# A change to a kernel

A Trainium2 kernel in Tile. Each change is traced through the code before it is run; then its result is given, and at the end why.

## The inputs

From the reference program:

~~~python
D_MODEL = 2048
BATCH = 1
SEQ = 256
DEPTH = 1
GLA_HEADS = 4
GLA_DK = D_MODEL // 8
GLA_DV = D_MODEL // 4
GLA_KEY_W = GLA_HEADS * GLA_DK
GLA_VAL_W = GLA_HEADS * GLA_DV
GLA_GATE_RANK = 16
GLA_GATE_TAU = 16.0
GLA_CHUNK = 64
CONV_CH = D_MODEL
CONV_WIDTH = 31
FFN_HIDDEN = (8 * D_MODEL + 3 * 256 - 1) // (3 * 256) * 256
RMS_EPS = 1e-6
LN_EPS = 1e-5
IN_SPLITS = (GLA_KEY_W, GLA_KEY_W, GLA_VAL_W, GLA_VAL_W, GLA_GATE_RANK, 2 * CONV_CH, 2 * D_MODEL)
IN_W = sum(IN_SPLITS)
kernel_name = 'hybrid_gla_conformer_conv_gated_merge'
_drawn_inputs = setup_inputs
def setup_inputs(seed: int = 0) -> dict:
    key = jax.random.key(seed)
    ks = jax.random.split(key, 19)
    L = DEPTH
    def nrm(k, shape, scale):
        return jax.random.normal(k, shape, jnp.float32) * scale
    return {
        'x': nrm(ks[0], (BATCH, SEQ, D_MODEL), 1.0),
        'norm_mix': 1.0 + nrm(ks[1], (L, D_MODEL), 0.02),
        'w_in': nrm(ks[2], (L, D_MODEL, IN_W), D_MODEL ** -0.5),
        'w_alpha2': nrm(ks[3], (L, GLA_GATE_RANK, GLA_KEY_W), GLA_GATE_RANK ** -0.5),
        'b_alpha2': nrm(ks[4], (L, GLA_KEY_W), 0.02),
        'gla_norm': 1.0 + nrm(ks[5], (L, GLA_VAL_W), 0.02),
        'w_o_gla': nrm(ks[6], (L, GLA_VAL_W, D_MODEL), GLA_VAL_W ** -0.5),
        'conv_w': nrm(ks[7], (L, CONV_WIDTH, CONV_CH), CONV_WIDTH ** -0.5),
        'conv_b': nrm(ks[8], (L, CONV_CH), 0.02),
        'conv_norm_g': 1.0 + nrm(ks[9], (L, CONV_CH), 0.02),
        'conv_norm_b': nrm(ks[10], (L, CONV_CH), 0.02),
        'w_pw2': nrm(ks[11], (L, CONV_CH, D_MODEL), CONV_CH ** -0.5),
        'b_pw2': nrm(ks[12], (L, D_MODEL), 0.02),
        'w_out': nrm(ks[13], (L, D_MODEL, D_MODEL), D_MODEL ** -0.5),
        'norm_ffn': 1.0 + nrm(ks[14], (L, D_MODEL), 0.02),
        'w_gate': nrm(ks[15], (L, D_MODEL, FFN_HIDDEN), D_MODEL ** -0.5),
        'w_up': nrm(ks[16], (L, D_MODEL, FFN_HIDDEN), D_MODEL ** -0.5),
        'w_down': nrm(ks[17], (L, FFN_HIDDEN, D_MODEL), FFN_HIDDEN ** -0.5),
        'norm_final': 1.0 + nrm(ks[18], (D_MODEL,), 0.02),
    }
def setup_inputs(seed=0):
    import zlib
    import numpy as np
    out = dict(_drawn_inputs(seed))
    spreads = {}
    factors = {'norm_mix': 3.376,
     'b_alpha2': 8.0,
     'gla_norm': 8.0,
     'conv_b': 16.455,
     'conv_norm_g': 56.408,
     'conv_norm_b': 62.876,
     'b_pw2': 42.136,
     'norm_ffn': 11.474,
     'norm_final': 8.073}
    for name, (base, spread) in spreads.items():
        noise = np.random.default_rng([zlib.crc32(name.encode()), seed]).standard_normal(out[name].shape)
        drawn = base * np.exp(spread * noise) if base else spread * noise
        out[name] = __import__('jax').numpy.asarray(drawn.astype(out[name].dtype))
    for name, factor in factors.items():
        out[name] = (out[name] * factor).astype(out[name].dtype)
    return out
~~~

## The kernel

This version passes the check below.

~~~python
from contextlib import ExitStack, nullcontext
from collections import deque
import concourse.bass as bass
from concourse import mybir
from concourse.masks import make_identity
from concourse._compat import with_exitstack
F32 = mybir.dt.float32
F32R = mybir.dt.float32r
AF = mybir.ActivationFunctionType
ALU = mybir.AluOpType
P = 128
T = 256
D = 2048
KT = D // P
HID = 5632
HT = HID // P
CW = 31
H = 4
NB = 512
Q0, K0, V0, R0, A0, U0, G0, GA0, GB0 = 0, 1024, 2048, 4096, 6144, 6160, 8208, 10256, 12304
P_MIX, P_CB, P_LG, P_LB, P_PB, P_GN, P_NF, P_BA = [i * 16 for i in range(8)]
LOOK = 4
RAW = 3
NA = 44
NPERS = 16
NF = 38
NX = 6
SEVEN = (3, 7)
NS = 8
WARM = 10
BUD, BG, BO = 1.22, 0.95, 1.05
@with_exitstack
def trunk(ctx: ExitStack, tc, xT, par, convw, ws, wal2, nfin, out):
    nc = tc.nc
    cpool = ctx.enter_context(tc.tile_pool(name="cpool", bufs=1))
    pers = ctx.enter_context(tc.tile_pool(name="pers", bufs=NPERS))
    wpool = ctx.enter_context(tc.tile_pool(name="wpool", bufs=LOOK + 1))
    dpool = ctx.enter_context(tc.tile_pool(name="dpool", bufs=1, space=bass.MemoryType.DRAM))
    mx = ExitStack()
    apool = mx.enter_context(tc.tile_pool(name="apool", bufs=NA, reuse_waits="tile"))
    tpool = mx.enter_context(tc.tile_pool(name="tpool", bufs=8, reuse_waits="tile"))
    ffn = {}
    pacc = ctx.enter_context(tc.tile_pool(name="pacc", bufs=8, space=bass.MemoryType.PSUM))
    uid = [0]
    def nm(s):
        uid[0] += 1
        return f"{s}_{uid[0]}"
    def atile(shape, dt=F32, s="a"):
        if ffn:
            return ffn["f"].tile(shape, dt, tag="f", name=nm(s))
        return apool.tile(shape, dt, tag="a", name=nm(s))
    def ttile(s="t"):
        if ffn:
            return atile([P, T], F32, s)
        return tpool.tile([P, T], F32, tag="t", name=nm(s))
    def ptile(dt=F32, s="p"):
        return pers.tile([P, NB], dt, tag="p", name=nm(s))
    def misc(shape=(P, 512)):
        return pacc.tile(list(shape), F32, tag="acc", name=nm("m"))
    v, sc, pe = nc.vector, nc.scalar, nc.tensor
    pr = cpool.tile([P, 8 * 16], F32, tag="pr", name="pr")
    nc.scalar.dma_start(pr, par)
    ones = cpool.tile([P, P], F32, tag="ones", name="ones")
    v.memset(ones, 1.0 / D)
    onesh = cpool.tile([P, P], F32, tag="onesh", name="onesh")
    v.memset(onesh, 1.0 / 512)
    eps6 = cpool.tile([P, 1], F32, tag="eps6", name="eps6")
    v.memset(eps6, 1e-6)
    eps5 = cpool.tile([P, 1], F32, tag="eps5", name="eps5")
    v.memset(eps5, 1e-5)
    ident = cpool.tile([P, P], F32, tag="ident", name="ident")
    make_identity(nc, ident)
    warm = misc()
    for i in range(WARM):
        pe.matmul(warm[:, 0:P], lhsT=ones, rhs=ones, start=True, stop=True)
    cw = cpool.tile([P, KT, CW], F32, tag="cw", name="cw")
    wa = []
    alr = cpool.tile([16, T], F32, tag="alr", name="alr")
    rstd = cpool.tile([P, T], F32, tag="rstd", name="rstd")
    dummy = cpool.tile([P, 1], F32, tag="dummy", name="dummy")
    ss = cpool.tile([P, 2, 5], F32, tag="ss", name="ss")
    def pcol(off, i):
        return pr[:, off + i:off + i + 1]
    def split(dst, src):
        sc.copy(dst[:, 0:T], src)
        v.tensor_tensor(dst[:, T:2 * T], src, dst[:, 0:T].bitcast(F32), op=ALU.subtract)
    tick = [0]
    order = {}
    done = set()
    class Work:
        def __init__(self):
            self.steps, self.last = deque(), 0
        def add(self, cost, fn, delay=0):
            self.steps.append((cost, fn, delay))
        def mark(self, name):
            self.add(0.0, lambda: done.add(name))
        def ready(self):
            return self.steps and self.last + self.steps[0][2] <= tick[0]
        def step(self):
            cost, fn, _ = self.steps.popleft()
            with ExitStack() as es:
                for e in "vp":
                    if e in order:
                        es.enter_context(tc.issue_after(order[e]))
                fn()
            self.last = tick[0]
            return cost
        def drain(self, name):
            while name not in done:
                self.step()
    conv_w_, gla_w_ = Work(), Work()
    credit = [0.0]
    def pump(amount):
        tick[0] += 1
        credit[0] = min(credit[0] + amount, 3.0)
        while credit[0] > 0 and (gla_w_.ready() or conv_w_.ready()):
            q = gla_w_ if gla_w_.ready() else conv_w_
            credit[0] -= q.step()
    blocks = []
    def add_block(width, nk, form, xs, evac, before=None, budget=BUD):
        blocks.append(dict(width=width, nk=nk, form=form, xs=xs, evac=evac,
                           before=before, budget=budget))
    loads = []
    staged = {}
    nload = [0]
    raws = {}
    def load_next():
        i = nload[0]
        if i >= len(loads):
            half_ahead()
            return
        nload[0] += 1
        g, e, n, k, kp, width = loads[i]
        first = i < len(blocks[0]["chunks"])
        if 0 < i and first:
            x_load(k, kp)
        if first or e == 0:
            size = n if first else 2 * n
            raw = (atile([P, NB], s="raw") if kp == 1 else
                   wpool.tile([P, 4 * NB], F32, tag="raw", name=nm("raw"), bufs=RAW))
            with tc.issue_after(order["s"]) if "s" in order else nullcontext():
                d = nc.sync.dma_start(raw[:, 0:size], ws[g, :, e:e + size])
            raws["t"] = raw
            if i == 0:
                order["s"] = d.ins
        r0 = 0 if first else e
        r = raws["t"][:, r0:r0 + n]
        if i == 0:
            x_load(k, kp)
        hi, lo = (wpool.tile([P, kp, width], F32R, tag=t, name=nm(t)) for t in ("hi", "lo"))
        fl = lambda t: t.rearrange("p k n -> p (k n)")
        order["a"] = sc.copy(fl(hi), r).ins
        gs = [x_gain(j) for j in range(k, k + kp)] if first else []
        order["v"] = v.tensor_tensor(fl(lo), r, fl(hi).bitcast(F32), op=ALU.subtract).ins
        for x in gs:
            XU.append(atile([P, 2 * T], F32R, "xu"))
            with tc.issue_after(order["a"]), tc.issue_after(order["v"]):
                split(XU[-1], x)
        staged[i] = (hi, lo)
    def run_blocks():
        group = 0
        for b in blocks:
            b["first"] = len(loads)
            kp = 2 * NB // b["width"]
            b["chunks"] = [(k, kp) for k in range(0, b["nk"], kp)]
            if b is blocks[0]:
                b["chunks"] = [(k, 1) for k in range(NS)] + b["chunks"][NS // 2:]
            for k, kp in b["chunks"]:
                at = k * b["width"]
                loads.append((group + at // (4 * NB), at % (4 * NB), kp * b["width"], k, kp, b["width"]))
            group += b["nk"] * b["width"] // (4 * NB)
        for b in blocks:
            if b["before"]:
                b["before"]()
            nch = len(b["chunks"])
            nt = b["width"] // P if b["form"] != "A" else 2
            acc = {}
            def part(c, n):
                hi, lo = staged[b["first"] + c]
                if c == 0:
                    acc[n] = pacc.tile([P, NB], F32, tag="acc", name=nm("acc"))
                a = acc[n]
                k0, kp = b["chunks"][c]
                for kk in range(kp):
                    k = k0 + kk
                    st, en = k == 0, k == b["nk"] - 1
                    x = b["xs"]()[k]
                    if b["form"] == "A":
                        xh, xl = x[n] if isinstance(x, list) else (
                            x[:, i * T + n * P:i * T + (n + 1) * P] for i in range(2))
                        pe.matmul(a, lhsT=xh, rhs=hi[:, kk, :], start=st, stop=False)
                        pe.matmul(a, lhsT=xh, rhs=lo[:, kk, :], start=False, stop=False)
                        last = pe.matmul(a, lhsT=xl, rhs=hi[:, kk, :], start=False, stop=en)
                    else:
                        xh, xl = x[:, 0:T], x[:, T:2 * T]
                        wh = hi[:, kk, n * P:(n + 1) * P]
                        wl = lo[:, kk, n * P:(n + 1) * P]
                        if b["form"] == "M":
                            pe.matmul(a, lhsT=wh, rhs=x, start=st, stop=False)
                            last = pe.matmul(a[:, T:2 * T], lhsT=wl, rhs=xh, start=False, stop=en)
                        else:
                            a1 = a[:, 0:T]
                            pe.matmul(a1, lhsT=wh, rhs=xh, start=st, stop=False)
                            pe.matmul(a1, lhsT=wh, rhs=xl, start=False, stop=False)
                            last = pe.matmul(a1, lhsT=wl, rhs=xh, start=False, stop=en)
                order["p"] = last.ins
                if c == nch - 1:
                    b["evac"](n, acc.pop(n))
            for c in range(nch):
                while nload[0] + halves[0] <= b["first"] + c + LOOK:
                    load_next()
                for n in range(nt):
                    part(c, n)
                del staged[b["first"] + c]
                pump(b["budget"])
    def merged_sum(a, bias=None):
        t1 = ttile("ms")
        if bias is None:
            sc.copy(t1, a[:, 0:T])
        else:
            sc.activation(t1, a[:, 0:T], AF.Identity, bias=bias)
        t2 = ttile("mt")
        v.tensor_tensor(t2, a[:, T:2 * T], t1, op=ALU.add)
        return t2
    def rms_bcast(dst, acc_t, mat, eps):
        m = misc()
        pe.matmul(m[:, 0:T], lhsT=mat, rhs=acc_t, start=True, stop=True)
        s = ttile("rs")
        sc.activation(s, m[:, 0:T], AF.Sqrt, bias=eps)
        v.reciprocal(dst, s)
    xp = []
    XU = []
    X = []
    ssum = []
    def x_load(k0, kp):
        if k0 % 2 == 0:
            xp.append(atile([P, 2, T], s="x"))
        with tc.issue_after(order["s"]):
            d = nc.sync.dma_start(xp[-1][:, k0 % 2:k0 % 2 + kp, :], xT[:, k0:k0 + kp, :])
        order["s"] = d.ins
    def x_gain(k):
        g = ttile("xg")
        v.tensor_scalar(g, xp[k // 2][:, k % 2, :], pcol(P_MIX, k), None, op0=ALU.mult)
        return g
    def x_sq(i):
        def f():
            q = atile([P, 2, T], s="sq")
            sc.activation(q, xp[i], AF.Square)
            if ssum:
                o = atile([P, 2, T], s="ssum")
                v.tensor_tensor(o, ssum[-1], q, op=ALU.add)
                ssum.append(o)
            else:
                ssum.append(q)
        return f
    def x_fold():
        f = ttile("sf")
        v.tensor_tensor(f, ssum[-1][:, 0, :], ssum[-1][:, 1, :], op=ALU.add)
        ssum.append(f)
    def x_norm():
        for i in range(8):
            conv_w_.add(0.6, x_sq(i))
        conv_w_.add(0.4, x_fold)
        conv_w_.add(1.7, lambda: rms_bcast(rstd, ssum[-1], ones, eps6), 1)
        conv_w_.mark("rstd")
        with tc.issue_after(order["s"]):
            nc.sync.dma_start(cw, convw)
        for i in range(2):
            wa.append(atile([16, NB], s="wa"))
            nc.sync.dma_start(wa[i], wal2[:, i * NB:(i + 1) * NB])
        for k in range(KT):
            conv_w_.add(0.7, x_scaled(k))
        conv_w_.mark("x")
    def x_scaled(k):
        def f():
            s = ptile(F32R, "xs")
            t = ttile("xn")
            v.scalar_tensor_tensor(t, in0=xp[k // 2][:, k % 2, :], scalar=pcol(P_MIX, k), in1=rstd,
                                   op0=ALU.mult, op1=ALU.mult)
            split(s, t)
            X.append(s)
        return f
    U = {}
    YC = {}
    US = {}
    def u_tile(i):
        if i // 2 not in U:
            U[i // 2] = atile([P, 2, T], s="u")
        return U[i // 2][:, i % 2, :]
    NU = 2
    def val_evac(blk):
        def f(n, a):
            u = u_tile(4 * blk + n)
            sc.copy(u, a[:, 0:T])
            v.tensor_tensor(u, a[:, T:2 * T], u, op=ALU.add)
        return f
    def gate_evac(blk):
        def f(n, a):
            i = 4 * blk + n
            if blk == 0 and n == 0:
                conv_w_.drain("rstd")
            t = merged_sum(a)
            s = ttile("sg")
            if blk < NU:
                v.tensor_tensor(s, t, rstd, op=ALU.mult)
                sc.activation(s, s, AF.Sigmoid)
                v.tensor_tensor(s, s, rstd, op=ALU.mult)
            else:
                sc.activation(s, t, AF.Sigmoid)
            v.tensor_tensor(u_tile(i), u_tile(i), s, op=ALU.mult)
            if n % 2:
                conv(i // 2)
        return f
    def conv(p):
        def first(j):
            def f():
                if j == 0:
                    YC[p] = atile([P, 2, T], s="yc")
                i = 2 * p + j
                sc.activation(YC[p][:, j, :], u_tile(i), AF.Identity,
                              scale=cw[:, i, CW - 1:CW], bias=pcol(P_CB, i))
            return f
        def tap(d, j):
            def f():
                i = 2 * p + j
                y = YC[p][:, j, :]
                v.scalar_tensor_tensor(y[:, d:T], in0=u_tile(i)[:, 0:T - d],
                                       scalar=cw[:, i, CW - 1 - d:CW - d], in1=y[:, d:T],
                                       op0=ALU.mult, op1=ALU.add)
            return f
        conv_w_.add(0.0, first(0))
        conv_w_.add(0.0, first(1))
        for d in range(1, CW):
            for j in range(2):
                conv_w_.add(0.37, tap(d, j))
    def layernorm():
        tmp = {}
        mu = cpool.tile([P, T], F32, tag="mu", name="mu")
        rs = cpool.tile([P, T], F32, tag="lnrs", name="lnrs")
        def addup(src, i):
            def f():
                if i == 0:
                    return
                o = atile([P, 2, T], s="ls")
                v.tensor_tensor(o, tmp["s"] if i > 1 else src(0), src(i), op=ALU.add)
                tmp["s"] = o
            return f
        def fold():
            o = ttile("lf")
            v.tensor_tensor(o, tmp["s"][:, 0, :], tmp["s"][:, 1, :], op=ALU.add)
            tmp["f"] = o
        for i in range(8):
            conv_w_.add(0.6, addup(lambda j: YC[j], i))
        conv_w_.add(0.35, fold)
        def mean():
            m = misc()
            pe.matmul(m[:, 0:T], lhsT=ones, rhs=tmp["f"], start=True, stop=True)
            sc.copy(mu, m[:, 0:T])
        conv_w_.add(0, mean, 2)
        def center(i):
            def f():
                v.tensor_tensor(YC[i], YC[i], mu.unsqueeze(1).broadcast_to([P, 2, T]), op=ALU.subtract)
                q = atile([P, 2, T], s="lq")
                sc.activation(q, YC[i], AF.Square)
                tmp[i] = q
            return f
        for i in range(8):
            conv_w_.add(0.6, center(i))
            conv_w_.add(0.6, addup(lambda j: tmp[j], i))
        conv_w_.add(0.35, fold)
        conv_w_.add(1.7, lambda: rms_bcast(rs, tmp["f"], ones, eps5), 2)
        def scale(i):
            def f():
                v.tensor_tensor(YC[i], YC[i], rs.unsqueeze(1).broadcast_to([P, 2, T]), op=ALU.mult)
                for j in range(2):
                    t = 2 * i + j
                    s = ttile("us")
                    sc.activation(s, YC[i][:, j, :], AF.Silu, scale=pcol(P_LG, t), bias=pcol(P_LB, t))
                    US[t] = atile([P, 2 * T], F32R, "us")
                    split(US[t], s)
            return f
        for i in range(8):
            conv_w_.add(1.3, scale(i))
        conv_w_.mark("conv")
    QK = {}
    VT = {}
    SR = {}
    OG = {}
    def qk_evac(which, blk):
        def f_(n, a):
            h, j = (4 * blk + n) // 2, n % 2
            if j == 0:
                QK[which, h] = atile([P, 2, T], s=which)
            d = QK[which, h][:, j, :]
            f = 1.0 / 16 if which == "q" else 1.0
            sc.activation(d, a[:, 0:T], AF.Copy, scale=f)
            v.scalar_tensor_tensor(d, in0=a[:, T:2 * T], scalar=f, in1=d, op0=ALU.mult, op1=ALU.add)
        return f_
    def v_evac(h):
        def f(n, a):
            VT[h, n] = atile([P, NB], s="v")
            sc.copy(VT[h, n], a)
        return f
    def alr_evac(n, a):
        sc.copy(alr, a[0:16, 0:T])
    def pair_evac(store, fn, s, after=None):
        def mk(blk):
            def f(n, a):
                i = 4 * blk + n
                if i % 2 == 0:
                    store[i // 2] = atile([P, 2, T], s=s)
                sc.activation(store[i // 2][:, i % 2, :], merged_sum(a), fn)
                if after and n == 3:
                    after(blk)
            return f
        return mk
    ST = [dict() for _ in range(H)]
    def c4(t):
        return t.rearrange("p j (c s) -> p (j c) s", s=64)
    def gla_att(h):
        st = ST[h]
        def z():
            m = misc()
            st["m"] = m
            for j in range(2):
                i = 2 * h + j
                pe.matmul(m[:, j * T:(j + 1) * T], lhsT=wa[i // 4][:, i % 4 * P:(i % 4 + 1) * P],
                          rhs=alr, start=True, stop=True)
        def decay():
            mn = atile([P, 2, T], s="mn")
            ab = atile([P, 2, T], s="ab")
            m = st.pop("m")
            for j in range(2):
                i = 2 * h + j
                mj = m[:, j * T:(j + 1) * T]
                sc.activation(ab[:, j, :], mj, AF.Abs, bias=pcol(P_BA, i))
                v.tensor_scalar(mn[:, j, :], mj, pcol(P_BA, i), 0.0, op0=ALU.add, op1=ALU.min)
            sc.activation(ab, ab, AF.Exp, scale=-1.0)
            sc.activation(ab, ab, AF.Ln, bias=1.0)
            st.update(b=mn, ab=ab)
        def decay2():
            v.tensor_tensor(st["b"], st["b"], st.pop("ab"), op=ALU.subtract)
        def cum(d):
            def f():
                o = atile([P, 2, T], s="cs")
                a_, o_ = c4(st["b"]), c4(o)
                sc.copy(o_[:, :, 0:d], a_[:, :, 0:d])
                v.tensor_tensor(o_[:, :, d:64], a_[:, :, d:64], a_[:, :, 0:64 - d], op=ALU.add)
                st["b"] = o
            return f
        def keys():
            b = st.pop("b")
            eb = atile([P, 2, T], s="eb")
            sc.activation(eb, b, AF.Exp, scale=1.0 / 16)
            en = atile([P, 2, 2, 64], s="en")
            odd = b.rearrange("p j (c h s) -> p j c h s", h=2, s=64)[:, :, :, 1, :]
            for j in range(2):
                sc.activation(en[:, j], odd[:, j], AF.Exp, scale=-1.0 / 16)
            df = atile([P, 2, T], s="df")
            v.tensor_tensor(c4(df), c4(b)[:, :, 63:64].broadcast_to([P, 8, 64]), c4(b), op=ALU.subtract)
            st.update(eb=eb, en=en, df=df)
        def keys2():
            df = st.pop("df")
            dk = atile([P, 2, T], s="dk")
            sc.activation(dk, df, AF.Exp, scale=1.0 / 16)
            dq = atile([P, 2, 2, 64], s="dq")
            even = df.rearrange("p j (c h s) -> p j c h s", h=2, s=64)[:, :, :, 0, :]
            for j in range(2):
                sc.activation(dq[:, j], even[:, j], AF.Exp, scale=-1.0 / 16)
            st.update(dk=dk, dq=dq, qs=[], ks=[])
        def queries(j):
            def f():
                eb, q = (t[:, j, :].rearrange("p (c s) -> p c s", s=64) for t in (st["eb"], QK["q", h]))
                dq = st["dq"][:, j]
                a = atile([P, 6, 64], s="qs")
                v.tensor_tensor(a[:, 0:4:2, :], q[:, 0::2, :], dq, op=ALU.mult)
                v.tensor_tensor(a[:, 1:4:2, :], q[:, 1::2, :], eb[:, 1::2, :], op=ALU.mult)
                v.tensor_tensor(a[:, 4, :], q[:, 2, :], eb[:, 2, :], op=ALU.mult)
                v.tensor_scalar(a[:, 5, :], a[:, 3, :], eb[:, 2, 63:64], None, op0=ALU.mult)
                st["qs"].append(a)
            return f
        def prods(j):
            def f():
                eb, dk, k = (t[:, j, :].rearrange("p (c s) -> p c s", s=64)
                             for t in (st["eb"], st["dk"], QK["k", h]))
                en = st["en"][:, j]
                a = atile([P, 6, 64], s="ks")
                v.tensor_tensor(a[:, 0::4, :], k[:, 0::2, :], dk[:, 0::2, :], op=ALU.mult)
                v.tensor_tensor(a[:, 1::4, :], k[:, 1::2, :], en, op=ALU.mult)
                v.tensor_tensor(a[:, 3, :], k[:, 1, :], dk[:, 1, :], op=ALU.mult)
                v.tensor_scalar(a[:, 2, :], a[:, 0, :], eb[:, 1, 63:64], None, op0=ALU.mult)
                st["ks"].append(a)
            return f
        def att():
            m = misc()
            qs, ks = st.pop("qs"), st.pop("ks")
            for c, ko, qo in ((0, 0, 0), (1, 4, 2), (2, 2, 4)):
                for j in range(2):
                    pe.matmul(m[:, c * P:(c + 1) * P], lhsT=ks[j][:, ko:ko + 2, :],
                              rhs=qs[j][:, qo:qo + 2, :], start=j == 0, stop=j == 1)
            raw = atile([P, 3 * P], s="at")
            sc.copy(raw, m[:, 0:3 * P])
            two = raw[:, 0:2 * P].rearrange("p (a b) -> p a b", a=2)
            nc.gpsimd.affine_select(out=two, in_=two, pattern=[[0, 2], [1, P]], compare_op=ALU.is_ge,
                                    fill=0.0, base=0, channel_multiplier=-1)
            st["at"] = raw
            for x in ("eb", "en", "dk", "dq"):
                st.pop(x)
        gla_w_.add(0.0, z, 1)
        gla_w_.add(0.7, decay, 1)
        gla_w_.add(0.6, decay2, 1)
        for d in (1, 2, 4, 8, 16, 32):
            gla_w_.add(0.6, cum(d), 1)
        gla_w_.add(0.6, keys, 1)
        gla_w_.add(0.0, keys2, 1)
        gla_w_.add(0.7, queries(0), 1)
        gla_w_.add(0.7, queries(1), 1)
        gla_w_.add(0.7, prods(0), 1)
        gla_w_.add(0.7, prods(1), 1)
        gla_w_.add(0.0, att, 2)
    def gla_out(h):
        st = ST[h]
        def outp(pp):
            def f():
                at = st["at"]
                m = misc()
                for q in range(2):
                    e = 2 * pp + q
                    es = slice(e * P, (e + 1) * P)
                    o = m[:, q * T:(q + 1) * T]
                    pe.matmul(o[:, 0:P], lhsT=VT[h, 0][:, es], rhs=at[:, 0:P], start=True, stop=True)
                    pe.matmul(o[:, P:T], lhsT=VT[h, 0][:, es], rhs=at[:, 2 * P:3 * P], start=True, stop=False)
                    pe.matmul(o[:, P:T], lhsT=VT[h, 1][:, es], rhs=at[:, P:2 * P], start=False, stop=True)
                t = atile([P, 2, T], s="o")
                sc.copy(t.rearrange("p a b -> p (a b)"), m)
                q_ = atile([P, 2, T], s="oq")
                sc.activation(q_, t, AF.Square)
                st["o", pp], st["q", pp] = t, q_
            return f
        def add():
            s2 = atile([P, 2, T], s="os")
            v.tensor_tensor(s2, st.pop(("q", 0)), st.pop(("q", 1)), op=ALU.add)
            s1 = ttile("of")
            v.tensor_tensor(s1, s2[:, 0, :], s2[:, 1, :], op=ALU.add)
            st["s1"] = s1
        def norm():
            r = atile([P, T], s="orr")
            rms_bcast(r, st.pop("s1"), onesh, eps6)
            st["r"] = r
        gla_w_.add(0.0, outp(0), 2)
        gla_w_.add(0.0, outp(1), 1)
        gla_w_.add(1.0, add, 1)
        gla_w_.add(1.7, norm, 1)
    def gla_gate(h):
        st = ST[h]
        def gate(e):
            def f():
                i = 4 * h + e
                t = ttile("og")
                v.scalar_tensor_tensor(t, in0=st["o", e // 2][:, e % 2, :], scalar=pcol(P_GN, i),
                                       in1=SR[i // 2][:, i % 2, :], op0=ALU.mult, op1=ALU.mult)
                t2 = ttile("og2")
                v.tensor_tensor(t2, t, st["r"], op=ALU.mult)
                OG[i] = atile([P, 2 * T], F32R, "ogs")
                split(OG[i], t2)
            return f
        for e in range(4):
            gla_w_.add(1.0, gate(e), 1)
        gla_w_.mark(("gla", h))
    SGA, SGB = {}, {}
    MG = {}
    XR = {}
    H2 = {}
    Y2 = []
    HS = {}
    GT = {}
    HTK = {}
    sums = {}
    def o_evac(blk):
        def f(n, a):
            i = 4 * blk + n
            t = merged_sum(a)
            g = SGA[i // 2][:, i % 2, :]
            v.tensor_tensor(g, t, g, op=ALU.mult)
        return f
    def pw_evac(blk):
        def f(n, a):
            i = 4 * blk + n
            t = merged_sum(a, pcol(P_PB, i))
            u = ttile("mg")
            v.tensor_tensor(u, t, SGB[i // 2][:, i % 2, :], op=ALU.mult)
            w = ttile("mg2")
            v.tensor_tensor(w, u, SGA[i // 2][:, i % 2, :], op=ALU.add)
            MG[i] = ptile(F32R, "mgs")
            split(MG[i], w)
        return f
    def out_before(blk):
        def f():
            if blk == 0:
                mx.close()
                es = ctx.enter_context
                ffn["f"] = es(tc.tile_pool(name="fpool", bufs=NF, reuse_waits="tile"))
                ffn["x"] = es(tc.tile_pool(name="xpool", bufs=NX, reuse_waits="tile"))
            for i in range(2 * blk, 2 * blk + 2):
                XR[i] = atile([P, 2, T], s="xr")
                nc.sync.dma_start(XR[i], xT[:, 2 * i:2 * i + 2, :])
        return f
    def out_evac(blk):
        def f(n, a):
            i = 4 * blk + n
            t = merged_sum(a)
            if i % 2 == 0:
                H2[i // 2] = atile([P, 2, T], s="h2")
            h = H2[i // 2][:, i % 2, :]
            v.tensor_tensor(h, t, XR[i // 2][:, i % 2, :], op=ALU.add)
            if i % 2 == 0:
                YP[i // 2] = atile([P, 2, T], s="yp")
            y = YP[i // 2][:, i % 2, :]
            v.tensor_scalar(y, h, pcol(P_NF, i), None, op0=ALU.mult)
            s = atile([P, 2 * T], F32R, "y2s")
            split(s, y)
            Y2.append(s)
            if i % 2 == 1:
                token_sums(i // 2, YP.pop(i // 2))
                q = atile([P, 2, T], s="hq")
                sc.activation(q, H2[i // 2], AF.Square)
                if i > 1:
                    o = atile([P, 2, T], s="hss")
                    v.tensor_tensor(o, sums["h"], q, op=ALU.add)
                    q = o
                sums["h"] = q
            if i == 15:
                fo = ttile("hf")
                v.tensor_tensor(fo, sums["h"][:, 0, :], sums["h"][:, 1, :], op=ALU.add)
                sums["f"] = fo
        return f
    r2 = cpool.tile([P, 2], F32, tag="r2", name="r2")
    H0, H1 = slice(0, P), slice(P, T)
    YP, SY, DY = {}, {}, {}
    HSV, HSD = {}, {}
    kp = tc.keep_in_program_order
    def token_sums(p, y):
        if p in SEVEN:
            f = atile([P, 4, P], s="sf")
            v.tensor_tensor(f[:, 0], y[:, 0, H1], y[:, 1, H1], op=ALU.subtract)
            v.tensor_tensor(f[:, 1], f[:, 0], y[:, 0, H0], op=ALU.subtract)
            v.tensor_tensor(f[:, 2], y[:, 0, H0], y[:, 0, H1], op=ALU.subtract)
            v.tensor_tensor(f[:, 3], y[:, 1, H0], f[:, 1], op=ALU.add)
            SY[p] = [atile([P, 4, P], F32R, "sy") for _ in range(2)]
            hi, lo = SY[p]
        else:
            f = atile([P, 2, P], s="df")
            v.tensor_tensor(f, y[:, :, H0], y[:, :, H1], op=ALU.subtract)
            DY[p] = atile([P, 2, 2, P], F32R, "dy")
            hi, lo = DY[p][:, 0], DY[p][:, 1]
        sc.copy(hi, f)
        v.tensor_tensor(lo, f, hi.bitcast(F32), op=ALU.subtract)
    gu = [("gu", b, p, "S" if p in SEVEN else "P") for b in range(11) for p in range(8)]
    HORDER = [9, 10] + list(range(9))
    dn = [("dn", q, p, "D") for q in range(2) for p in range(22)]
    steps = gu + dn
    halves = [0]
    prepared = {}
    g0 = [0]
    vt = dict(d=0.0, p=0.0)
    def wsrc(i):
        what, b, p, _ = steps[i]
        if what == "gu":
            return [(g0[0] + 8 * b + 4 * n + p // 2, p % 2 * 2 * NB) for n in range(2)]
        k2 = 2 * HORDER[p // 2] + p % 2
        return [(g0[0] + 88 + 11 * (2 * b + n) + k2 // 2, k2 % 2 * 2 * NB) for n in range(2)]
    def wt(tag):
        return wpool.tile([P, 2, NB], F32R, tag=tag, name=nm(tag))
    def xt(s, dt=F32R):
        return ffn["x"].tile([P, 2, NB], dt, tag="x", name=nm(s))
    def cast(dst, src):
        kp(sc.copy(dst, src))
    def sub(dst, src, hi):
        kp(v.tensor_tensor(dst, src, hi.bitcast(F32), op=ALU.subtract))
    def step_ops(i):
        kind = steps[i][3]
        w = prepared[i] = {}
        def load():
            raw = w["raw"] = wpool.tile([P, 2, 2, NB], F32, tag="raw", name=nm("raw"), bufs=RAW)
            for n, (g, at) in enumerate(wsrc(i)):
                kp(nc.sync.dma_start(raw[:, n], ws[g, :, at:at + 2 * NB].rearrange("p (k n) -> p k n", k=2)))
        def hi_of(key, src, tile):
            def f():
                w[key] = [tile("hi"), None]
                cast(w[key][0], src())
            return f
        def lo_of(key, src, tile):
            def f():
                hi = w[key][0]
                w[key][1] = tile("lo")
                sub(w[key][1], src(), hi)
            return f
        r = lambda n: lambda: w["raw"][:, n]
        if kind != "S":
            return [(0, "s", 0, load)] + [op for h in range(2) for op in
                                          ((h, "a", 0, hi_of(h, r(h), wt)), (h, "d", 1.224, lo_of(h, r(h), wt)))]
        def t13():
            raw = w["raw"]
            t = w["t"] = xt("t13", F32)
            fl = raw.rearrange("p a k n -> p (a k) n")
            kp(v.tensor_tensor(t, fl[:, 0::3], raw[:, 1, 0:1].broadcast_to([P, 2, NB]), op=ALU.add))
        def t2():
            raw = w["raw"]
            kp(v.tensor_tensor(raw[:, 1, 0], w["t"][:, 1], raw[:, 0, 0], op=ALU.add))
        def t4():
            raw = w["raw"]
            kp(v.tensor_tensor(w["t"][:, 0], raw[:, 1, 0], raw[:, 0, 1], op=ALU.add))
        def hi4():
            t = w["t4"] = xt("t4")
            cast(t[:, 0], w["t"][:, 0])
        def lo4():
            sub(w["t4"][:, 1], w["t"][:, 0], w["t4"][:, 0])
            del w["t"]
        tt = lambda: w["t"]
        return [(0, "s", 0, load), (0, "a", 0, hi_of(0, r(0), wt)), (0, "d", 1.224, t13),
                (0, "a", 0, hi_of("t13", tt, xt)), (0, "d", 1.224, lo_of(0, r(0), wt)), (0, "d", 0.684, t2),
                (1, "a", 0, hi_of(1, r(1), wt)), (1, "d", 1.224, lo_of("t13", tt, xt)), (1, "d", 0.684, t4),
                (1, "a", 0, hi4), (1, "d", 1.224, lo_of(1, r(1), wt)), (1, "d", 0.684, lo4)]
    todo = deque()
    listed = [0]
    def fill():
        if len(todo) < 8 and listed[0] < len(steps):
            i = listed[0]
            listed[0] += 1
            todo.extend((2 * i + h, e, c, f) for h, e, c, f in step_ops(i))
    def next_prep(upto):
        fill()
        if not todo or todo[0][0] > upto:
            return False
        vector = False
        while todo and todo[0][0] <= upto and not (vector and todo[0][1] == "d"):
            _, e, cost, f = todo.popleft()
            f()
            vt["d"] += cost
            vector = vector or e == "d"
            fill()
        return True
    def half_ahead():
        while next_prep(halves[0]):
            pass
        halves[0] += 1
    def y_op(k, t):
        return [Y2[k][:, i * T + t * P:i * T + (t + 1) * P] for i in range(2)]
    def products(i):
        what, b, p, kind = steps[i]
        w = prepared[i]
        half = lambda key, j: [t[:, j] for t in w[key]]
        if what == "dn":
            hb = HORDER[p // 2]
            out = []
            for t in range(2):
                for n in range(2):
                    prs = []
                    for j in range(2):
                        jj = slice((p % 2 * 2 + j) * P, (p % 2 * 2 + j + 1) * P)
                        prs.append(([x[:, jj] for x in HSV[hb, t]], half(n, j)))
                    out.append(((t, n), prs))
            return out
        k0, k1 = 2 * p, 2 * p + 1
        if kind == "P":
            dd = [[DY[p][:, i, j] for i in range(2)] for j in range(2)]
            return [(2, [(y_op(k0 + j, 0), half(0, j)) for j in range(2)]),
                    (4, [(y_op(k0 + j, 1), half(0, j)) for j in range(2)]),
                    (5, [(y_op(k0 + j, 1), half(1, j)) for j in range(2)]),
                    (3, [(dd[j], half(1, j)) for j in range(2)])]
        s = [[t[:, j] for t in SY[p]] for j in range(4)]
        t4 = [w["t4"][:, 0], w["t4"][:, 1]]
        return [(1, [(y_op(k0, 0), half(0, 0))]),
                (6, [(s[1], half(1, 0))]),
                (7, [(s[2], half("t13", 1))]),
                (2, [(y_op(k1, 0), half(0, 1))]),
                (4, [(y_op(k1, 1), t4)]),
                (5, [(s[0], half("t13", 0))]),
                (3, [(s[3], half(1, 1))])]
    evac = deque()
    turns = deque()
    def pump_d():
        while vt["d"] < vt["p"]:
            if evac and evac[0][0] <= vt["d"]:
                _, cost, f = evac.popleft()
                vt["d"] += cost
                f()
            elif next_prep(2 * cur[0] + 4):
                pass
            elif evac and evac[0][0] <= vt["p"]:
                vt["d"] = max(vt["d"], evac[0][0])
            else:
                vt["d"] = vt["p"]
    cur = [0]
    def turn(ready, f):
        turns.append((ready, 0.45, f))
    def later(cost, f, wait=0.0):
        evac.append((vt["p"] + wait, cost, f))
    def gu_evac(blk):
        e = {}
        def new(key):
            e[key] = atile([P, NB], s=key)
            return e[key]
        tt = lambda dst, x, y, op=ALU.add: kp(v.tensor_tensor(dst, x, y, op=op))
        def silu(t, n):
            kp(sc.activation(t, t, AF.Silu, scale=r2[:, n:n + 1]))
        def b1(a):
            kp(sc.copy(new("s"), a))
        def b6(a):
            tt(new("u2"), a, e["s"])
        def b7(a):
            tt(new("u3"), a, e["u2"])
        def b2(a):
            tt(e["s"], a, e["s"])
            silu(e["s"], 0)
        def b4(a):
            tt(new("g"), a, e["u3"])
            silu(e["g"], 1)
        def b5(a):
            tt(e["u3"], a, e["u3"], ALU.subtract)
            tt(e["u2"], a, e["u2"], ALU.subtract)
        def gated(key, g, n):
            x = e[key]
            kp(v.scalar_tensor_tensor(x, in0=x, scalar=r2[:, n:n + 1], in1=e[g], op0=ALU.mult, op1=ALU.mult))
            back(blk, n, x)
        def b3(a):
            tt(e["u2"], a, e["u2"])
        def done_bank(b, a):
            if b == 1:
                b1(a)
            elif b == 5:
                later(1.4, lambda: b5(a))
            elif b == 3:
                later(0.7, lambda: b3(a))
                later(0.7, lambda: gated("u3", "g", 1))
                later(0.7, lambda: gated("u2", "s", 0))
            else:
                later(0.7, lambda: {6: b6, 7: b7, 2: b2, 4: b4}[b](a))
        return done_bank
    def back(blk, n, x):
        st = {}
        def t():
            m = misc()
            for j in range(4):
                kp(pe.transpose(m[:, j * P:(j + 1) * P], x[:, j * P:(j + 1) * P], ident))
            later(0.7, lambda: cut(m), 0.2)
        def cut(m):
            hi, lo = HSV[blk, n] = ptile(F32R, "hsh"), ptile(F32R, "hsl")
            cast(hi, m)
            sub(lo, m, hi)
            if blk not in HORDER[:2]:
                d = HSD[blk, n] = dpool.tile([2, P, NB], F32, tag=f"hs{blk}{n}", name=nm("hsd"))
                for z, q in enumerate((hi, lo)):
                    nc.gpsimd.dma_start(d[z], q.bitcast(F32))
        turn(vt["p"] + 4.0, t)
    def reload(blk):
        for n in range(2):
            if blk == 8:
                h = xt("hr")
                hi, lo = h[:, 0], h[:, 1]
            else:
                hi, lo = (atile([P, NB], F32R, "hr") for _ in range(2))
            for z, q in enumerate((hi, lo)):
                kp(nc.sync.dma_start(q.bitcast(F32), HSD[blk, n][z]))
            HSV[blk, n] = (hi, lo)
    def h2_norm():
        m = misc()
        for h in range(2):
            kp(pe.matmul(m[:, h:h + 1], lhsT=sums["f"][:, h * P:(h + 1) * P], rhs=ones[:, 0:1],
                         start=True, stop=True))
        s = cpool.tile([P, 2], F32, tag="r2s", name="r2s")
        kp(sc.activation(s, m[:, 0:2], AF.Sqrt, bias=eps6))
        later(0.2, lambda: kp(v.reciprocal(r2, s)), 0.5)
    def h2_turn(th, nb):
        def f():
            m = misc()
            for q in range(4):
                i = 4 * nb + q
                kp(pe.transpose(m[:, q * P:(q + 1) * P], H2[i // 2][:, i % 2, th * P:(th + 1) * P], ident))
            HTK[th, nb] = ptile(s="htk")
            kp(sc.copy(HTK[th, nb], m))
        return f
    NFT = {}
    def dn_evac(q):
        def add(t, nb, a, p0=0, p1=NB, c=None):
            h = HTK[t, nb]
            kp(v.tensor_tensor(h[:, p0:p1], a[:, p0:p1], h[:, p0:p1], op=ALU.add))
            sq = atile([P, NB], s="dq")
            c = nb if c is None else c
            kp(sc.activation(sq[:, p0:p1], h[:, p0:p1], AF.Square, accum_out=ss[:, t, c:c + 1]))
        def scaled(t, nb):
            h = HTK[t, nb]
            kp(v.tensor_tensor(h, h, NFT[nb], op=ALU.mult))
        def final(t, a):
            add(t, 3, a, 0, 256, 3)
            add(t, 3, a, 256, 512, 4)
            s1 = cpool.tile([P, 1], F32, tag=f"s1{t}", name=nm("s1"))
            kp(v.reduce_sum(s1, ss[:, t, :], axis=mybir.AxisListType.X))
            s2 = cpool.tile([P, 1], F32, tag=f"s2{t}", name=nm("s2"))
            kp(sc.activation(s2, s1, AF.Sqrt, scale=1.0 / D, bias=eps6))
            s3 = cpool.tile([P, 1], F32, tag=f"s3{t}", name=nm("s3"))
            kp(v.reciprocal(s3, s2))
            for m in (0, 1, 3, 2):
                o = atile([P, NB], s="fin")
                if m % 3:
                    kp(sc.mul(o, HTK[t, m], s3))
                elif m == 3:
                    kp(v.scalar_tensor_tensor(o, in0=HTK[t, 3], scalar=s3, in1=NFT[3], op0=ALU.mult,
                                              op1=ALU.mult))
                else:
                    kp(v.tensor_scalar(o, HTK[t, m], s3, None, op0=ALU.mult))
                kp(nc.sync.dma_start(out[t * P:(t + 1) * P, m * NB:(m + 1) * NB], o))
        def done_bank(b, a):
            t, n = b
            nb = 2 * q + n
            if nb == 3:
                later(1.5, lambda: final(t, a))
            else:
                later(0.7, lambda: add(t, nb, a))
                later(0.7, lambda: scaled(t, nb))
        return done_bank
    def run_ffn():
        for r, (f, c) in enumerate([(h2_norm, 0.25)] + [(h2_turn(th, nb), 0.45) for th in range(2) for nb in range(4)]):
            turns.append((14.0 + 2.5 * r, c, f))
        uses = {}
        for i, (what, b, p, kind) in enumerate(steps):
            for bank in ({"S": (1, 6, 7, 2, 4, 5, 3), "P": (2, 4, 5, 3)}.get(kind) or
                         [(t, n) for t in range(2) for n in range(2)]):
                uses.setdefault((what, b, bank), []).append(i)
        acc, evacs = {}, {}
        i = 0
        while i < len(steps):
            now = [i, i + 1] if i == len(steps) - 2 else [i]
            cur[0] = i
            while next_prep(2 * now[-1] + 1):
                pass
            what, b, p, kind = steps[i]
            if what == "dn" and b == 0:
                if p == 0:
                    for z in range(2):
                        nf = xt("nf", F32)
                        for y in range(2):
                            NFT[2 * z + y] = nf[:, y]
                            kp(nc.sync.dma_start(nf[:, y], nfin[(2 * z + y) * NB:(2 * z + y + 1) * NB]
                                                 .partition_broadcast(P)))
                    Y2.clear(), SY.clear(), DY.clear()
                if p < 9:
                    reload(HORDER[2 + p])
            if what == "dn" and (b, p) == (1, 4):
                kp(sc.activation(dummy, eps6, AF.Sqrt))
            if (what, b) not in evacs:
                evacs[what, b] = (gu_evac if what == "gu" else dn_evac)(b)
            groups = [products(j) for j in now]
            for z in range(len(groups[0])):
                while turns and turns[0][0] <= vt["p"]:
                    _, cost, f = turns.popleft()
                    vt["p"] += cost
                    f()
                for j, g in zip(now, groups):
                    bank, prs = g[z]
                    u = uses[what, b, bank]
                    if j == u[0]:
                        acc[bank] = misc()
                    a = acc[bank]
                    for q, ((xh, xl), (wh, wl)) in enumerate(prs):
                        st, en = j == u[0] and q == 0, j == u[-1] and q == len(prs) - 1
                        kp(pe.matmul(a, lhsT=xh, rhs=wh, start=st, stop=False))
                        kp(pe.matmul(a, lhsT=xh, rhs=wl, start=False, stop=False))
                        kp(pe.matmul(a, lhsT=xl, rhs=wh, start=False, stop=en))
                        vt["p"] += 0.682
                    if j == u[-1]:
                        evacs[what, b](bank, acc.pop(bank))
                pump_d()
            for j in now:
                del prepared[j]
            i += len(now)
        while evac:
            evac.popleft()[2]()
    xu = lambda: XU
    xx = lambda: X
    def b_scaled():
        conv_w_.drain("x")
        xp.clear()
        XU.clear()
        ssum.clear()
    for blk in range(4):
        src = xu if blk < NU else xx
        add_block(NB, KT, "M", src, val_evac(blk),
                  before=b_scaled if blk == NU else None, budget=0.0 if blk == 0 else BG)
        add_block(NB, KT, "M", src, gate_evac(blk),
                  before=x_norm if blk == 0 else None, budget=BG)
    add_block(P, KT, "S", xx, alr_evac)
    for blk in range(2):
        add_block(NB, KT, "M", xx, qk_evac("k", blk))
    for blk in range(2):
        add_block(NB, KT, "M", xx, qk_evac("q", blk))
    def att_all():
        for h in range(H):
            gla_att(h)
    for h in range(4):
        add_block(NB, KT, "A", xx, v_evac(h), before=att_all if h == 0 else None)
    rk = pair_evac(SR, AF.Silu, "sr", after=lambda h: (gla_out(h), gla_gate(h)))
    for blk in range(4):
        add_block(NB, KT, "M", xx, rk(blk))
    ga = pair_evac(SGA, AF.Sigmoid, "sga")
    for blk in range(4):
        add_block(NB, KT, "M", xx, ga(blk), before=layernorm if blk == 0 else None)
    gb = pair_evac(SGB, AF.Sigmoid, "sgb")
    for blk in range(4):
        add_block(NB, KT, "M", xx, gb(blk))
    for blk in range(4):
        add_block(NB, KT, "M", lambda: OG, o_evac(blk),
                  before=(lambda: gla_w_.drain(("gla", 3))) if blk == 0 else None, budget=BO)
    for blk in range(4):
        add_block(NB, KT, "M", lambda: US, pw_evac(blk),
                  before=(lambda: conv_w_.drain("conv")) if blk == 0 else None)
    for blk in range(4):
        add_block(NB, KT, "M", lambda: MG, out_evac(blk), before=out_before(blk))
    g0[0] = sum(b["nk"] * b["width"] for b in blocks) // (4 * NB)
    run_blocks()
    run_ffn()
def kernel(**inputs):
    import numpy as _np
    import concourse.bacc as _bacc
    import concourse.tile as _tile
    from concourse import mybir as _mybir
    from concourse.bass_utils import run_bass_kernel_spmd as _run
    a = {k: _np.asarray(w) for k, w in inputs.items()}
    cols = lambda w: w.reshape(-1, P).T
    par = _np.concatenate([cols(a[n][0]) for n in (
        "norm_mix", "conv_b", "conv_norm_g", "conv_norm_b", "b_pw2", "gla_norm", "norm_ffn", "b_alpha2")]
        + [cols(a["b_alpha2"][0])], axis=1)
    def pack(name, cols, width=NB):
        w = a[name][0]
        for c in cols:
            k = 4 * NB // width
            b = w[:, c:c + width].reshape(-1, k, P, width).transpose(0, 2, 1, 3)
            packed.append(b.reshape(-1, P, 4 * NB))
    def span(c, n):
        return range(c, c + n, NB)
    packed = []
    for c in range(0, D, NB):
        pack("w_in", (U0 + c, G0 + c))
    pack("w_in", (A0,), P)
    for c, n in ((K0, 1024), (Q0, 1024), (V0, D), (R0, D), (GA0, D), (GB0, D)):
        pack("w_in", span(c, n))
    for name in ("w_o_gla", "w_pw2", "w_out"):
        pack(name, span(0, D))
    for c in range(0, HID, NB):
        pack("w_gate", (c,))
        pack("w_up", (c,))
    pack("w_down", span(0, D))
    feeds = {
        "xT": a["x"][0].T.reshape(KT, P, T).transpose(1, 0, 2),
        "par": par,
        "convw": a["conv_w"][0].T.reshape(KT, P, CW).transpose(1, 0, 2),
        "weights": _np.concatenate(packed),
        "w_alpha2": a["w_alpha2"][0],
        "norm_final": a["norm_final"],
    }
    nc = _bacc.Bacc("TRN2", target_bir_lowering=False, num_devices=1)
    arrays, args = {}, []
    for name, w in feeds.items():
        w = _np.ascontiguousarray(w)
        arrays[f"in_{name}_dram"] = w
        args.append(nc.dram_tensor(f"in_{name}_dram", w.shape, _mybir.dt.from_np(w.dtype),
                                   kind="ExternalInput").ap())
    args.append(nc.dram_tensor("out_0_dram", (T, D), _mybir.dt.float32, kind="ExternalOutput").ap())
    with _tile.TileContext(nc) as tc:
        trunk(tc, *args)
    r = _run(nc, [arrays], core_ids=[0])
    return r.results[0]["out_0_dram"].reshape(1, T, D)
~~~

## The check

Each version is built for the chip and then run in the instruction-level simulator with its race detector on. The run must end, and the outputs must be finite and agree with the reference within bounds. A version can fail by a data race, a semaphore race, a deadlock, NaN or inf, wrong values, a read of memory that it has not written, or a refusal by the build. The simulator fills memory that was never written with NaN and refuses most reads of bytes that still belong to an earlier tile. Tile gives a tile its slot at its first write; tiles of one tag take their slots in the order in which the code first writes them, while other ready work may be reordered; a deadlock over slots is found when the kernel is built.

## Change 1, to the kernel above

~~~diff
--- before.py
+++ after.py
@@ -23,9 +23,9 @@
 RAW = 3
 NA = 44
 NPERS = 16
-NF = 38
-NX = 6
-SEVEN = (3, 7)
+NF = 36
+NX = 7
+SEVEN = ((3, 7), (3, 7))
 NS = 8
 WARM = 10
 BUD, BG, BO = 1.22, 0.95, 1.05
@@ -640,22 +640,25 @@
     HSV, HSD = {}, {}
     kp = tc.keep_in_program_order
     def token_sums(p, y):
-        if p in SEVEN:
+        kinds = [p in z for z in SEVEN]
+        parts = []
+        if any(kinds):
             f = atile([P, 4, P], s="sf")
             v.tensor_tensor(f[:, 0], y[:, 0, H1], y[:, 1, H1], op=ALU.subtract)
             v.tensor_tensor(f[:, 1], f[:, 0], y[:, 0, H0], op=ALU.subtract)
             v.tensor_tensor(f[:, 2], y[:, 0, H0], y[:, 0, H1], op=ALU.subtract)
             v.tensor_tensor(f[:, 3], y[:, 1, H0], f[:, 1], op=ALU.add)
             SY[p] = [atile([P, 4, P], F32R, "sy") for _ in range(2)]
-            hi, lo = SY[p]
-        else:
+            parts.append((f, *SY[p]))
+        if not all(kinds):
             f = atile([P, 2, P], s="df")
             v.tensor_tensor(f, y[:, :, H0], y[:, :, H1], op=ALU.subtract)
             DY[p] = atile([P, 2, 2, P], F32R, "dy")
-            hi, lo = DY[p][:, 0], DY[p][:, 1]
-        sc.copy(hi, f)
-        v.tensor_tensor(lo, f, hi.bitcast(F32), op=ALU.subtract)
-    gu = [("gu", b, p, "S" if p in SEVEN else "P") for b in range(11) for p in range(8)]
+            parts.append((f, DY[p][:, 0], DY[p][:, 1]))
+        for f, hi, lo in parts:
+            sc.copy(hi, f)
+            v.tensor_tensor(lo, f, hi.bitcast(F32), op=ALU.subtract)
+    gu = [("gu", b, p, "S" if p in SEVEN[b % 2] else "P") for b in range(11) for p in range(8)]
     HORDER = [9, 10] + list(range(9))
     dn = [("dn", q, p, "D") for q in range(2) for p in range(22)]
     steps = gu + dn
@@ -785,13 +788,14 @@
                 _, cost, f = evac.popleft()
                 vt["d"] += cost
                 f()
-            elif next_prep(2 * cur[0] + 4):
+            elif next_prep(2 * cur[0] + 4 + freed[0]):
                 pass
             elif evac and evac[0][0] <= vt["p"]:
                 vt["d"] = max(vt["d"], evac[0][0])
             else:
                 vt["d"] = vt["p"]
     cur = [0]
+    freed = [0]
     def turn(ready, f):
         turns.append((ready, 0.45, f))
     def later(cost, f, wait=0.0):
@@ -827,7 +831,7 @@
             tt(e["u2"], a, e["u2"])
         def done_bank(b, a):
             if b == 1:
-                b1(a)
+                later(0.0, lambda: b1(a))
             elif b == 5:
                 later(1.4, lambda: b5(a))
             elif b == 3:
@@ -951,7 +955,10 @@
             if (what, b) not in evacs:
                 evacs[what, b] = (gu_evac if what == "gu" else dn_evac)(b)
             groups = [products(j) for j in now]
+            freed[0] = 0
             for z in range(len(groups[0])):
+                if kind != "D":
+                    freed[0] = 0
                 while turns and turns[0][0] <= vt["p"]:
                     _, cost, f = turns.popleft()
                     vt["p"] += cost
~~~

### Trace

1. The diff, in order.
 - `NF` 38 to 36 (slots of tag "f" in `fpool`) and `NX` 6 to 7 (slots of tag "x" in `xpool`). `SEVEN` becomes a pair of tuples.
 - `token_sums`: `kinds` and `parts` select `SY[p]` and/or `DY[p]` and their temporaries. `gu` picks "S" by `SEVEN[b % 2]`.
 - `pump_d`: the preparation limit gains `freed[0]`, a new list set to 0 in `run_ffn`.
 - `done_bank`: the copy of bank 1 into `e["s"]` goes through `later(0.0, ...)`.

2. Space. An "f" slot holds at most 512 fp32, or 2048 B; an "x" slot is `[P, 2, NB]`, or 4096 B. Before: 38*2048 + 6*4096 = 102400 B. After: 36*2048 + 7*4096 = 102400 B. The total is unchanged, so this adds no demand on SBUF.

3. Do the new `kinds` select different work? `SEVEN[0]` and `SEVEN[1]` are both `(3, 7)`. For p = 3 and 7, `kinds` is `[True, True]`: only the SY branch runs. For any other p it is `[False, False]`: only the DY branch runs. `parts` has one entry either way, with the same `sc.copy` and subtraction as before. `f`, `hi` and `lo` are all bound before the loop. In `gu`, blocks 0, 1 and 10 all give S at p = 3 and 7. `products` therefore always finds the operand it names. `*SY[p]` unpacks two tiles, giving the three names that the loop expects.

4. Does `freed` alter look-ahead? It is created before `run_ffn`, and every assignment writes 0. The limit stays `2 * cur[0] + 4`. The "hi" and "lo" tags have `LOOK + 1` = 5 slots: at step i, halves 2i to 2i+4 are five, and half 2i-1 belongs to the finished step i-1. Nothing changes.

5. Can `b6` read `e["s"]` before deferred `b1` creates it? At p = 7, bank 1 ends at z = 0 and bank 6 at z = 1. Both enter the deque `evac`, which is popped only by `popleft`, so `b1` creates and writes "s" before `b6`, and `b2` follows later. No KeyError and no unwritten read.

6. Does the delay hold a PSUM bank too long? From p = 3 a block holds banks 1, 6, 7, 2, 4, 5 and 3, seven of eight. Bank 1 is queued at z = 0 of p = 7; p advances 0.682 per group. Preparation newly allowed in step 5 costs 4.356 against 5.456 of p, and in step 6 costs 5.04 against 5.456, so `vt["d"]` stays near `vt["p"]` with about one operation of overshoot. The zero-cost `b1` is popped a few groups later, inside step 7. The next block's first bank can take the eighth slot, and later ones find bank 1 free. The copy reads a finished accumulator, and Tile orders it against the bank's next writer. This hunk does no harm.

7. Is 36 enough for tag "f"? After `mx.close()`, both `atile` and `ttile` use it, and a `[P, T]` tile also takes a whole slot. First trip, i = 0 and 1 of `out_evac`: XR 4, H2 1, Y2 up to 2, YP 1, DY 1 plus a few temporaries, far below 36. Middle, after i = 7: H2 4, Y2 8, DY 3 and SY 2 persist, 17 in all, plus one `sums["h"]` and the loaded XR tiles. There is room.

8. Last trip, i = 15. Live on entry: H2[0..7] 8, Y2 15, DY for p = 0, 1, 2, 4, 5, 6 6, SY[3] 2, XR[7] 1, YP[7] 1, `sums["h"]` 1, a total of 34. `merged_sum` writes "ms" and "mt": 36, just fitting. Once the addition into `h` is done, both are free and so is XR[7]: 33. `Y2[15]` makes 34, and the "sf" temporary 35. After the four "sf" operations and the split, YP[7] can go: 34. SY[7] `hi` and `lo` make 36, again fitting. Once `lo` is computed, "sf" goes: 35.

9. Continuing: `q = atile([P, 2, T], s="hq")` with `sc.activation(q, H2[i // 2], AF.Square)` takes slot 36. Then comes `o = atile([P, 2, T], s="hss")` with `v.tensor_tensor(o, sums["h"], q, op=ALU.add)`. Live before it: H2 8 + Y2 16 + DY 6 + SY 4 = 34, plus old `sums["h"]` and `q` = 36. The write of `o` needs a 37th tile. The old sum and `q` are both inputs of that instruction, so neither can be released before it. With 38 slots there was one spare here.

10. Could one of the 34 be released by work reordered ahead? Y2, DY and SY are stationary operands through gate/up block 10. The H2 tiles are read by `h2_turn` transposes, all inside `kp` on PE. The first turn is `h2_norm`, ready at 14.0, whose matmul reads `sums["f"]`, computed from `sums["h"]`, which is `o`. The matmul groups of steps 0 to 2 alone add 16.368 to p, so `h2_norm` stands on PE before step 3 and before every `h2_turn`. PE cannot pass it, so no H2 tile and no last use of Y2, DY or SY is reachable. XR tiles are already counted as released, and the extra "x" slot cannot hold an "f" tile.

11. The cycle is closed: `o` waits for an "f" slot; H2, Y2, DY and SY wait for PE work behind `h2_norm`; `h2_norm` waits for `sums["f"]`, which waits for `o`. The old sum and `q` wait for `o` directly. It depends on counts, not on timing, because even the most eager releases leave 36 tiles. The other hunks come out equivalent or harmless, so no earlier failure competes. The forecast is a slot deadlock found when the kernel is built, at the final addition of squared sums.

Verdict before the run: it deadlocks (chance of passing: 5 in 100).

### Result

The version deadlocked.

~~~text
DeadlockException: Deadlock detected!
Tile raw_1754_9518 (needed by I-9519, InstDMACopy from kernel.py::689) is waiting for a slot of tag 'raw' of pool 'wpool' (bufs=3); all of that tag's slots are held by raw_1731_9409, raw_1736_9426, raw_1745_9484.
Tile hss_1725_9377 (needed by I-9378, InstTensorTensor from kernel.py::629) is waiting for a slot of tag 'f' of pool 'fpool' (bufs=36); all of that tag's slots are held by dy_1560_8625, dy_1571_8660, dy_1609_8857, dy_1660_9095, dy_1672_9132, dy_1710_9331, h2_1553_8603, h2_1564_8638, h2_1602_8835, h2_1614_8872, h2_1653_9073, h2_1665_9110, h2_1703_9309, h2_1715_9346, hq_1724_9375, hss_1712_9336, sy_1621_8897, sy_1622_8898, sy_1722_9371, sy_1723_9372, y2s_1555_8607, y2s_1558_8620, y2s_1566_8642, y2s_1569_8655, y2s_1604_8839, y2s_1607_8852, y2s_1616_8876, y2s_1619_8889, y2s_1655_9077, y2s_1658_909 [cut]
If the tiles on a line above must be live at the same time, raise bufs= for their tag or give some of them another tag.
  line 1076, in kernel: with _tile.TileContext(nc) as tc:
~~~

## Trying a fix

Steps 8 to 11 of the trace found this fault: `hss_1725_9377` is the thirty-seventh tile of step 9, and `hss_1712_9336` and `hq_1724_9375` are the two inputs that hold slots 35 and 36 of tag 'f' (bufs=36). The list is cut within the `y2s` names. `NF = 36` set it off.

~~~diff
--- before.py
+++ after.py
@@ -626,7 +626,5 @@
                 sc.activation(q, H2[i // 2], AF.Square)
                 if i > 1:
-                    o = atile([P, 2, T], s="hss")
-                    v.tensor_tensor(o, sums["h"], q, op=ALU.add)
-                    q = o
+                    v.tensor_tensor(q, sums["h"], q, op=ALU.add)
                 sums["h"] = q
             if i == 15:
~~~

Adding into `q` takes no slot, so the peak is the 36 tiles at the write of "hq"; the old sum then goes and "hf" makes 36 again. Nothing is spare, so one miscounted tile would deadlock again. Later, the 32 "hr" tiles leave four for the tiles of block 10, then for "dq" and "fin", which looks sufficient. The deferred `b1` was never reached at run time and is the remaining risk. The raw line should vanish with its cause. Chance of passing: 86 in 100.

The patched version passed the check.

The run passed, so the deadlock is gone and the 36 "f" slots suffice; the patched version was not run on a chip. The patch cures the fault for the check and keeps every line of the change. It gives up the separate tile for the sum and leaves no spare slot at that point. The "ms" and "mt" tiles of `merged_sum` reach 36 too. The deferred `b1` has now run with the rest, but not alone, so it is not proven.

## Why change 1 failed

The rule comes from the message and from the check's text: a tile's first write waits for a free slot of its tag, and an input of that same write cannot give up its slot first. With `NF = 38` the former kernel had one slot more than the 37 that the last addition needs, and that protected `out_evac`. The `raw` line is likely a consequence: those loads are further along the same FFN chain.

On a chip. The build stops while the instructions are being ordered, so no program exists and nothing reaches a chip.

The trace in hindsight. The forecast was right. Steps 8 and 9 decided it, and step 10 gives the release cycle correctly.

Step 7 is false at "XR 4": `range(2 * blk, 2 * blk + 2)` gives 2 for block 0. The finding does not use it. Step 3 is false where it says that `hi` and `lo` are bound before the loop: in the new `token_sums` only `f` is, and `for f, hi, lo in parts` itself binds the other two from the tuples. Its conclusion stands.

The trace did not foresee the line on `raw`. Step 6 left out the `misc()` banks that the turns take. The patched version passed with the deferred `b1` of steps 5 and 6 in it, which agrees with their conclusion that the delay does no harm.

To carry over. When a change lowers `bufs` of a tag shared by many tiles, count where the tag is fullest, here the last trip, every tile that only later work can release. Then add those inputs and the output of the instruction that produces what that later work waits for, where they take slots of the tag and are not counted yet.
